# A change to a kernel

A Trainium2 kernel in raw Bass. Each change is traced through the code before it is run; then its result is given, and at the end why.

## The inputs

From the reference program:

~~~python
D_MODEL = 1024
BATCH = 1
SEQ = 2048
DEPTH = 1
D_MIX = D_MODEL
DN_WIDTH = D_MIX // 2
DN_HEADS = 4
DN_HEAD_DIM = DN_WIDTH // DN_HEADS
DN_CONV = 4
DN_CHUNK = 64
CF_WIDTH = D_MIX - DN_WIDTH
CF_KERNEL = 31
IN_COLS = 4 * DN_WIDTH + 2 * DN_HEADS + 2 * CF_WIDTH
N_GROUPS = 8
EXPERTS_PER_GROUP = 8
N_EXPERTS = N_GROUPS * EXPERTS_PER_GROUP
TOP_K = 2
D_EXPERT = D_MODEL // 2
MOE_BLOCK = 128
EPS = 1e-6
N_MOD = 6
kernel_name = "hybrid_deltanet_conformer_hmoe_block"
F32 = jnp.float32
_drawn_inputs = setup_inputs
def setup_inputs(seed: int = 0) -> dict:
    key = jax.random.key(seed)
    ks = jax.random.split(key, 32)
    L, D = DEPTH, D_MODEL
    nrm = lambda k, shape, s: jax.random.normal(k, shape, F32) * s
    gain = lambda k, shape: 1.0 + 0.02 * jax.random.normal(k, shape, F32)
    dt = jnp.exp(jax.random.uniform(ks[7], (L, DN_HEADS), F32) * (math.log(0.1) - math.log(1e-3)) + math.log(1e-3))
    return {
        "x": nrm(ks[0], (BATCH, SEQ, D), 1.0),
        "c": nrm(ks[1], (BATCH, D), 1.0),
        "w_ada": nrm(ks[2], (L, D, N_MOD * D), 0.5 * D ** -0.5),
        "b_ada": nrm(ks[3], (L, N_MOD * D), 0.02),
        "norm_pre_mix": gain(ks[4], (L, D)),
        "norm_post_mix": gain(ks[5], (L, D)),
        "w_in": nrm(ks[6], (L, D, IN_COLS), D ** -0.5),
        "dn_conv_w": nrm(ks[8], (L, DN_CONV, 3 * DN_WIDTH), DN_CONV ** -0.5),
        "dn_a_log": jnp.log(jax.random.uniform(ks[9], (L, DN_HEADS), F32, 1.0, 16.0)),
        "dn_dt_bias": dt + jnp.log(-jnp.expm1(-dt)),
        "dn_norm_w": gain(ks[10], (L, DN_HEAD_DIM)),
        "cf_pw1_b": nrm(ks[11], (L, 2 * CF_WIDTH), 0.02),
        "cf_dw_w": nrm(ks[12], (L, CF_KERNEL, CF_WIDTH), CF_KERNEL ** -0.5),
        "cf_dw_b": nrm(ks[13], (L, CF_WIDTH), 0.02),
        "cf_ln_w": gain(ks[14], (L, CF_WIDTH)),
        "cf_ln_b": nrm(ks[15], (L, CF_WIDTH), 0.02),
        "w_out": nrm(ks[16], (L, D_MIX, D), D_MIX ** -0.5),
        "norm_pre_ffn": gain(ks[17], (L, D)),
        "norm_post_ffn": gain(ks[18], (L, D)),
        "w_router_group": nrm(ks[19], (L, D, N_GROUPS), D ** -0.5),
        "b_router_group": nrm(ks[20], (L, N_GROUPS), 0.01),
        "w_router_expert": nrm(ks[21], (L, D, N_EXPERTS), D ** -0.5),
        "b_router_expert": nrm(ks[22], (L, N_EXPERTS), 0.01),
        "w_gate": nrm(ks[23], (L, N_EXPERTS, D, D_EXPERT), D ** -0.5),
        "w_up": nrm(ks[24], (L, N_EXPERTS, D, D_EXPERT), D ** -0.5),
        "w_down": nrm(ks[25], (L, N_EXPERTS, D_EXPERT, D), D_EXPERT ** -0.5),
    }
def setup_inputs(seed=0):
    import zlib
    import numpy as np
    out = dict(_drawn_inputs(seed))
    spreads = {}
    factors = {'cf_ln_b': 2.693, 'norm_post_ffn': 8.0, 'b_router_expert': 2.887}
    for name, (base, spread) in spreads.items():
        noise = np.random.default_rng([zlib.crc32(name.encode()), seed]).standard_normal(out[name].shape)
        drawn = base * np.exp(spread * noise) if base else spread * noise
        out[name] = __import__('jax').numpy.asarray(drawn.astype(out[name].dtype))
    for name, factor in factors.items():
        out[name] = (out[name] * factor).astype(out[name].dtype)
    return out
~~~

## The kernel

This version passes the check below. Parts that the changes do not touch are left out, as marked.

~~~python
import itertools
from contextlib import ExitStack
import numpy as np
import concourse.bass as bass
from concourse import mybir
from concourse.alu_op_type import AluOpType as ALU
P = 128
SEQ, D = 2048, 1024
NCH = SEQ // P
KD = D // P
HEADS, HD = 4, 128
DNW = HEADS * HD
# ... lines 13 to 23 left out
DE = 512
KE = DE // P
EPS = 1e-6
ROOT_D = float(D) ** 0.5
HB = P // 2
PAIRS = NE // 2
GROUPS, EACH = 11, 4
FULL = 9
LONG, SHORT = 2 * GROUPS, EACH * GROUPS
POS = LONG + SHORT
SHORTS = [j for j in range(SHORT) if j < EACH * FULL or j % EACH != EACH - 1]
QB = P // 4
STEPS = 2 * SEQ // HB + GROUPS + len(SHORTS) - GROUPS
I_START = POS
I_SHORT = I_START + LONG + 1
I_STEP = I_SHORT + SHORT
I_COLS = I_STEP + STEPS + 1
# ... lines 41 to 43 left out
ADA = 6 * D // 512
ADA_FIRST = 4
ADA_EARLY = ADA - 2
PT = 32
# ... lines 48 to 53 stand in the diff
SLOT = 3 * KD * DE
FORCED = float(1 << 18)
FIRST_RANK, LAST_RANK = GROUPS, NE - 1
F32, BF16, I32, U32 = mybir.dt.float32, mybir.dt.bfloat16, mybir.dt.int32, mybir.dt.uint32
# ... lines 58 to 64 left out
CH_LNW, CH_LNB = CH_DWB + CFG, CH_DWB + 2 * CFG
CH_COLS = CH_DWB + 3 * CFG
C_ID, C_UI, C_US, C_LS, C_ONE, C_LV = 0, 1, 2, 3, 4, 5
# ... lines 68 to 80 left out
    seen, at = {}, {}
    for h, half in BLOCKS:
        way = (side_at(src, h, half), side_at(dst, h, half))
        at[h, half] = (way[0], seen.get(way, 0))
# ... lines 85 to 94 left out
def build_mixer(nc, t, r, dram):
    sems = []
    with ExitStack() as own:
        def sb(name, shape, dt=F32):
            return own.enter_context(nc.sbuf_tensor(name, shape, dt))
        def sem(name):
            sems.append(nc.alloc_semaphore(name))
            return sems[-1]
# ... lines 103 to 114 left out
        x1 = sb("x1", [P, D])
# ... lines 116 to 154 left out
        def ps(name, shape):
            return own.enter_context(nc.psum_tensor(name, shape, F32))
# ... lines 157 to 168 left out
        (x_loaded, x_ss, x_var, x_rstd, xn_ready, xnT_ps, hT_ready) = map(sem, (
            "x_loaded", "x_ss", "x_var", "x_rstd", "xn_ready", "xnT_ps", "hT_ready"))
        (cfa_ps, cfb_ps, q_ps, k_ps, v_ps, z_ps) = map(sem, (
            "cfa_ps", "cfb_ps", "q_ps", "k_ps", "v_ps", "z_ps"))
        (cfa_evac, cfb_evac, q_evac, k_evac, v_evac, z_evac) = map(sem, (
            "cfa_evac", "cfb_evac", "q_evac", "k_evac", "v_evac", "z_evac"))
        halo_dn, halo_cf, glu_done, cf_tap, dn_tap, z_ready = map(sem, (
            "halo_dn", "halo_cf", "glu_done", "cf_tap", "dn_tap", "z_ready"))
        (ba_biased, ba_neg, ba_exp, ba_ln, beta_den, softplus, g_ready, gU_ready, dec_ps, gates_ps,
         dec_exp, gates_exp, EU_masked, EU_ready) = map(sem, (
            "ba_biased", "ba_neg", "ba_exp", "ba_ln", "beta_den", "softplus", "g_ready", "gU_ready",
            "dec_ps", "gates_ps", "dec_exp", "gates_exp", "EU_masked", "EU_ready"))
        (qkv_act, qk_sq, kr_ps, vr_ps, ssq_ps, ssn_ready, ssk_ready, ssk_eps, k_copied, kdec_ready,
         k_scale, sqk_ready, vs_ready, kk_ps, attn_ps, KT_ready, attnT_ready) = map(sem, (
            "qkv_act", "qk_sq", "k_rows_ps", "v_rows_ps", "ssq_ps", "ssn_ready", "ssk_ready", "ssk_eps",
            "k_copied", "kdec_ready", "k_scale", "sqk_ready", "vs_ready", "kk_ps", "attn_ps", "KT_ready", "attnT_ready"))
        (strict_ready, g0_ready, v0_ready, d0_ps, d0_ready, el_ps, v_ready, dn_ready, p6_ps, p6_ready, n6_ps,
         m_ready) = map(sem, (
            "strict_ready", "g0_ready_", "v0_ready", "d0_ps", "d0_ready", "elimination_ps", "v_ready_", "dn_ready",
            "p6_ps", "p6_ready", "n6_ps", "m_ready"))
        (kS_ps, eS_ready, x_ready, oS_ps, vn_ps, vn_ready, oa_ps, dS_ps, S_decayed, S_ready, o_step, o_ss, o_rs,
         o_gated, oT_ps, oT_ready) = map(sem, (
            "kS_ps", "eS_ready", "xv_ready", "oS_ps", "vn_ps", "vn_ready", "oa_ps", "dS_ps", "S_decayed", "S_ready",
            "o_step", "o_ss", "o_rs", "o_gated", "oT_ps", "oT_ready"))
        csum_half, csum_ready, vsum_half, vsum_ready = map(sem, (
            "channel_sum_half", "channel_sum", "square_sum_half", "square_sum"))
        (mean_ps, xc_ready, xc_sq, var_ps, lnr_var, lnr_ready, lnd_ready, lnr_ps, cfn_ready, cf_ready) = map(sem, (
            "mean_ps", "xc_ready", "xc_sq", "var_ps", "lnr_var", "lnr_ready", "lnd_ready", "lnr_ps", "cfn_ready",
            "cf_ready"))
        (xr_loaded, mix_ps, mix_ss, mix_var, mix_rstd, mix_normed, x1_ready, x1_ss, x1_var, x1_rstd,
         h2n_ready, x1_out, h2n_out, h2T_ps, h2T_ready, lg_ps, lg_ready, lg_out, o_den, consts_set) = map(sem, (
# ... lines 200 to 206 stand in the diff
        ONCE = {name: (signal, n + 1) for signal, names in (
            (vector_once, ("bias_cleared", "selc_set", "masks_placed", "masks_set", "adab_set", "params_set", "scale1_0", "scale1_1",
                           "scale2_0", "scale2_1", "early_tot", "picked", "first_ready", "h2T_late")),
            (tensor_once, ("adab_ps", "early_ps", "picked_ps")), (scalar_once, ("c_silu", "decay_exp")))
            for n, name in enumerate(names)}
        wa_in = [sem(f"w_ada_in{n}") for n in range(ADA_FIRST)]
        win_in = [sem(f"w_in_in{n}") for n in range(6)]
        wout_in = [sem("w_out_in0"), sem("w_out_in1")]
        ada_ps, part_read, sum_ps, sum_read, g2_out = map(sem, (
            "ada_ps", "ada_part_read", "ada_sum_ps", "ada_sum_read", "g2_out"))
        ident = t.cst[:, C_ID, :]
# ... lines 218 to 222 left out
        x1d = dram["x1"].rearrange("(n p) d -> n p d", p=P)
# ... lines 224 to 234 left out
        def _(sp):
# ... lines 236 to 238 left out
            def load_xr(i):
# ... lines 240 to 242 left out
                sp.dma_start(x1[:], chunk(xd, i)).then_inc(xr_loaded, 16)
            def stores(i):
                sp.wait_ge(x1_ready, i + 1)
                sp.dma_start(chunk(x1d, i), x1[:]).then_inc(x1_out, 16)
# ... lines 247 to 263 left out
            for n, (first, last) in enumerate(WIN_PARTS):
# ... lines 265 to 269 left out
                sp.dma_start(t.win[:, :, first:last], dram["w_in"][:, :, first:last]).then_inc(win_in[n], 16)
# ... lines 271 to 296 left out
            sp.dma_start(t.ids0, dram["ids"]).then_inc(early_in, 16)
# ... lines 298 to 310 left out
        def _(pe):
# ... lines 312 to 442 left out
            def first_transposes(i):
                pe.wait_ge(g0_ready, i + 1)
                pe.sem_inc(inverse_step, 1)
# ... lines 446 to 733 left out
        def _(act):
# ... lines 735 to 738 left out
            def front_hT(j, first=0, last=KD):
                act.wait_ge(xnT_ps, j + 1)
                act.wait_ge(z_ps, j)
                for k in range(first, last):
                    ins = act.activation(hT[:, k, :], pj[1 - k // 4][:, k % 4, :], ACT.Identity, bias=t.B1[:, k:k + 1],
                                         scale=t.A1[:, k:k + 1])
# ... lines 745 to 807 left out
            def ln_act(i, first=0, last=CFG, routed=None):
                act.wait_ge(cfn_ready, i + 1)
                act.wait_ge(lg_ps, i if routed is None else routed)
                for g in range(first, last):
                    ins = act.activation(mixT[:, HEADS + g, :], xc[:, g, :], ACT.Silu,
                                         bias=t.chp[:, CH_LNB + g:CH_LNB + g + 1],
                                         scale=t.chp[:, CH_LNW + g:CH_LNW + g + 1])
# ... lines 815 to 833 left out
            def last_p_evac(i):
                act.wait_ge(p6_ps, i + 1)
                act.wait_ge(n6_ps, i)
                act.activation(P6[rows(1), :, :], b5[rows(1), 0:2, :].rearrange("p a (b c) -> p (a b) c", b=2),
                               ACT.Copy, scale=-1.0).then_inc(p6_ready, 1)
# ... lines 839 to 850 left out
            def x1_squares(i):
                act.wait_ge(x1_ready, i + 1)
                act.activation(junk[:], x1[:], ACT.Square, accum_out=ss2).then_inc(x1_ss, 1)
            def h2(i, first=0, last=KD):
                act.wait_ge(h2T_ps, i + 1)
                for k in range(first, last):
                    ins = act.activation(mixT[:, k, :], wideT[:, k, :], ACT.Identity, bias=t.B2[:, k:k + 1],
                                         scale=t.A2[:, k:k + 1])
                if last == KD:
                    ins.then_inc(h2T_ready, 1)
            def h2_half(i):
                act.wait_ge(h2T_ps, i + 1)
                for k in range(KD // 2):
                    ins = act.activation(mixT[:, k, :], wideT[:, k, :], ACT.Identity, bias=t.B2[:, k:k + 1],
                                         scale=t.A2[:, k:k + 1])
                ins.then_inc(h2T_ready, 1)
            def h2_aside(i, first, last):
# ... lines 868 to 870 left out
                for k in range(first, last):
                    ins = act.activation(glut_zn[:, k, :], pj[k // 4][:, k % 4, :], ACT.Identity, bias=t.B2[:, k:k + 1],
                                         scale=t.A2[:, k:k + 1])
# ... lines 874 to 999 left out
            front_gates(0)
            front_hT(1)
            ada_evac(5)
# ... lines 1003 to 1012 stand in the diff
                pool.wait_ge(after, j + 1)
                pool.tensor_tensor(mid, src, eps_d, ALU.add).then_inc(var, 1)
                pool.wait_ge(var, j + 1)
# ... lines 1016 to 1076 left out
            def ln_rstd(i):
# ... lines 1078 to 1081 left out
                pool.tensor_tensor(lnd, ident, lnr[:].to_broadcast([P, P]), ALU.mult).then_inc(lnd_ready, 1)
# ... lines 1083 to 1148 left out
        def _(dve):
# ... lines 1150 to 1303 left out
            def h2(i):
# ... lines 1305 to 1400 left out
            def pick_first():
# ... lines 1402 to 1407 left out
                dve.tensor_scalar(first_at[0:NE, :], first_pick[0:NE, :], first_rank[0:NE, :], None, ALU.is_equal).then_inc(vector_once, 1)
            def place_first():
                dve.wait_ge(*ONCE["picked_ps"])
                dve.wait_ge(*ONCE["picked"])
                dve.tensor_copy(r.first[:], e_ids).then_inc(vector_once, 1)
# ... lines 1413 to 1453 left out
            LATE, FIRST_LATE, LAST_LATE = 27, 20, 30
# ... lines 1455 to 1457 left out
            dve.tensor_reduce(selc[:], ident[:, 0:P:PT], AXX, ALU.add).then_inc(vector_once, 1)
# ... lines 1459 to 1513 left out
def load_long(eng, r, dram, m, expert, u):
    dst = r.longdn[u][:] if m == 2 else r.longgu[u][:, m * KD:(m + 1) * KD, :]
    eng.dma_start(dst.rearrange("p k f -> p (k f)"), weights_of(dram, m, expert)).then_inc(r.long_in[m][u], 16)
# ... lines 1517 to 1523 left out
def routing_programs(r, t, dram):
    def sem(name):
        return t.ctx.enter_context(t.nc.semaphore(name))
# ... lines 1527 to 1543 left out
    ge, eq, ohg, sel, oh1, oh2, ew, gs, tot, W = c.ge, c.eq, c.ohg, c.sel, c.oh1, c.oh2, c.ew, c.gs, c.tot, c.W
# ... lines 1545 to 1556 left out
    dk2, rowf, stepf, idf = (in_slot(2, NCH) for _ in range(4))
# ... lines 1558 to 1566 left out
    step, shifted, gexp, need_e2, e2, m_ready, rank_ps, perm_ready, order_ps, diag_ready, base_ps = map(
        sem, ("route_step", "group_shifted", "group_exp", "gap_ready", "gap_exp", "choices_ready",
              "rank_ps", "perm_ready", "order_ps", "diag_ready", "base_ps"))
    where_ready, row_made, step_pool, step_dve, table_ps, rankers_set = map(sem, (
        "where_ready", "row_made", "step_made_pool", "step_made_dve", "table_ps", "rankers_set"))
    info_ready, ready = sem("info_ready"), sem("route_ready")
    begun_ready, short_ps = sem("begun_ready"), sem("short_ps")
    setup_set, counts_bf, sums_step, sums_ready = map(sem, ("setup_set", "counts_in_bf16", "sums_step", "sums_ready"))
# ... lines 1575 to 1581 left out
    away = in_slot(len(turns_act), STEPS + 2)
    negid = in_slot(2, NCH)
    step_away, step_act, negid_set = sem("steps_away_made"), sem("step_made_act"), sem("minus_id_set")
    def route_sync(sp):
        sp.wait_ge(info_ready, 1)
        short = short_expert(sp, r, 1)
        for m in range(3):
            sp.wait_ge(r.short_in[m], 16)
# ... lines 1590 to 1595 stand in the diff
        pool.memset(rank_at[:], -1.0)
        for row, (narrow, half, wide) in ((widths, (QB, HB, P - QB)), (recips, (128.0, 64.0, 128.0 / 3)), (least, (1.0, 1.0, 1.0)),
                                          (lane_of, (AT_WIDTH, 2 * AT_WIDTH, 3 * AT_WIDTH + AT_ROW))):
            long, short = in_groups(row)
            pool.memset(long[:, :, 0], float(wide))
            pool.memset(long[:, :, 1], float(half) + (2.0 * AT_ROW if row is lane_of else 0.0))
            pool.memset(short[:, :, 0], float(narrow))
            pool.memset(short[:, 0:FULL, 1:], float(half))
            pool.memset(short[:, FULL:, 1:EACH - 1], float(half))
            pool.memset(short[:, FULL:, EACH - 1], 0.0 if row is least else float(half))
# ... lines 1606 to 1608 left out
        pool.memset(lanes[:, FULL:, EACH - 1], -float(AT_STEP)).then_inc(setup_set, 1)
# ... lines 1610 to 1617 left out
        pool.memset(r.xg[:], 0.0).then_inc(r.cleared, 1)
# ... lines 1619 to 1625 left out
        pool.wait_ge(ready, 1)
        pool.wait_ge(r.cleared, 1)
        pool.indirect_dma_start(out=r.xg[:], out_offset=None, in_=dram["h2"],
                                in_offset=bass.IndirectOffsetOnAxis(ap=r.tok[:, 0:1], axis=0),
                                bounds_check=SEQ - 1, oob_is_err=False).then_inc(r.x_in, 16)
    def route_scalar(act):
# ... lines 1632 to 1637 left out
        for a, places in enumerate(ACT_AT):
            own_turns = [(a * len(places) + m, PIECE * a + n) for m, n in enumerate(places)]
            for m, n in own_turns:
                act.activation(away[:, m, :], srow[:], ACT.Abs, bias=stepf[:, n // NCH, n % NCH:n % NCH + 1],
                               scale=-1.0).then_inc(step_away, 1)
            for m, n in own_turns:
                act.wait_ge(step_away, m + 1)
                act.activation(stepoh[:, n, :], away[:, m, :], ACT.Relu, bias=idf[:, n // NCH, n % NCH:n % NCH + 1],
                               scale=negid[:, n // NCH, n % NCH:n % NCH + 1]).then_inc(step_act, 1)
    def route_tensor(pe):
# ... lines 1648 to 1657 left out
        for half in range(2):
# ... lines 1659 to 1664 left out
        pe.matmul(ip[0:1, POS:POS + STEPS + 1], begun[:], t.cst[:, C_ID, 0:STEPS + 1], start=True, stop=True).then_inc(short_ps, 1)
# ... lines 1666 to 1669 left out
        for n in range(2 * NCH):
# ... lines 1671 to 1673 left out
            if n in turns_pool:
                pe.wait_ge(step_pool, turns_pool.index(n) + 1)
            elif n in turns_act:
                pe.wait_ge(step_act, turns_act.index(n) + 1)
            else:
                pe.wait_ge(step_dve, turns_dve.index(n) + 1)
# ... lines 1680 to 1683 left out
    def route_vector(dve):
        count = [0]
        def then(ins):
            count[0] += 1
            ins.then_inc(step, 1)
            dve.wait_ge(step, count[0])
# ... lines 1690 to 1712 left out
        dve.tensor_scalar(perm[0:NE, :], rank_at[0:NE, :], rankcol[0:NE, :], None,
                          ALU.is_equal).then_inc(perm_ready, 1)
        dve.wait_ge(order_ps, 1)
        dve.wait_ge(perm_ready, 1)
        dve.tensor_copy(r.info[0:1, 0:POS], ip[0:1, 0:POS]).then_inc(info_ready, 1)
# ... lines 1718 to 1741 left out
        dve.tensor_copy(r.info[0:1, I_START:I_SHORT], starts[0:1, :]).then_inc(info_ready, 1)
        dve.tensor_copy(r.info[0:1, I_SHORT:I_STEP], from_one[0:1, LONG:]).then_inc(info_ready, 1)
# ... lines 1744 to 1748 left out
        dve.tensor_scalar(r.info[0:1, I_STEP:I_STEP + STEPS + 1], ip[0:1, POS:POS + STEPS + 1], -1.0, None, ALU.add).then_inc(info_ready, 1)
# ... lines 1750 to 1773 left out
        dve.scalar_tensor_tensor(rowf[:], done_rows, float(QB), ranki[:], ALU.mult, ALU.add).then_inc(where_ready, 1)
        dve.wait_ge(where_ready, 1)
        rows_of = rowf[:].rearrange("p k t -> p (k t)")
        def row_onehots(first):
            dve.tensor_tensor(rowoh[:, first:first + PIECE, :], over_heads(rowio[:], PIECE),
                              over_cols(rows_of[:, first:first + PIECE], P), ALU.is_equal).then_inc(row_made, 1)
# ... lines 1780 to 1783 left out
        for first in range(0, 2 * NCH, PIECE):
            row_onehots(first)
            for n in turns_dve:
                if first <= n < first + PIECE:
# ... lines 1788 to 1792 left out
        then(dve.reciprocal(r.wts[:, :, 0], gs))
        then(dve.tensor_tensor(r.wts[:, :, 1], r.wts[:, :, 0], ew, ALU.mult))
        dve.wait_ge(info_ready, 4)
        dve.wait_ge(table_ps, 1)
        then(dve.tensor_scalar(free[:], tb[:, 0:STEPS + 2], 0.0, float(FREE_ROW + 1), ALU.is_equal, ALU.mult))
        then(dve.scalar_tensor_tensor(r.ids[:].bitcast(I32), tb[:, 0:STEPS + 2], -1.0, free[:], ALU.add, ALU.add))
# ... lines 1799 to 1807 stand in the diff
            return own.enter_context(nc.sbuf_tensor(name, shape, dt))
        def sem(name):
            return t.ctx.enter_context(nc.semaphore(name))
        xg, xT = r.xg, t.scratch[:, 0:D].rearrange("p (k c) -> p k c", k=KD)
        y, hs = t.scratch[:, D:2 * D], t.scratch[:, 2 * D:2 * D + DE]
        hT = t.scratch[:, 2 * D + DE:2 * D + 2 * DE].rearrange("p (k c) -> p k c", k=KE)
        gcol, scol = r.gcol, sb("scatter_rows", [P, 1], U32)
        gu_ps, x_ps, y_ps = (own.enter_context(nc.psum_tensor(n, [P, 2, DE], F32)) for n in ("gate_up_ps", "xT_ps", "y_ps"))
# ... lines 1816 to 1818 left out
        hp = own.enter_context(nc.psum_tensor("hidT_ps", [P, KE, P], F32))
        yp = [y_ps[:, n, :] for n in range(2)]
        moe_ps = [gu_ps, x_ps, y_ps]
        cleared, gcol_set, x_in = r.cleared, r.gcol_set, r.x_in
        (scol_set, y_out, xT_ps, xT_ready, gate_done, up_done, silu_done, hid_ready,
         hidT_done, hidT_ready, y0_done, y1_done, y0_ready, y1_ready) = map(sem, (
            "scatter_rows_set", "y_out", "xT_done", "xT_ready", "gate_done",
            "up_done", "silu_done", "hid_ready", "hidT_done", "hidT_ready", "y0_done", "y1_done", "y0_ready",
# ... lines 1827 to 1832 stand in the diff
        junk2 = xT[:].rearrange("p k c -> p (k c)")
# ... lines 1834 to 1849 stand in the diff
        x1d = dram["x1"].rearrange("(n p) d -> p n d", p=P)
        od = dram["out"].rearrange("o (n p) d -> (o n) p d", p=P)
        ident = t.cst[:, C_ID, :]
        SIDES = ((slice(0, QB), (slice(QB, HB), slice(HB, HB + QB), slice(HB + QB, P))), (slice(0, HB), (slice(HB, P),)))
        def start_of(eng, a):
            return eng.value_load(r.info[0:1, bass.ds(a + I_START, 1)], min_val=0, max_val=STEPS)
        def end_of(eng, a):
# ... lines 1857 to 1863 stand in the diff
            route_sync(sp)
            freed = (gate_done, up_done, y1_done)
            def behind(n, following, next_short, v, a=None, u=None):
                end = sp.value_load(r.info[0:1, bass.ds(following + I_SHORT, 1)], min_val=1, max_val=STEPS)
                short = short_expert(sp, r, next_short)
                if a is not None:
                    last, long = end_of(sp, a), long_expert(sp, r, a + 2)
                for m in range(3):
                    sp.wait_ge(r.short_in[m], 16 * (n + 2))
                    sp.wait_ge(freed[m], end)
                    if a is not None:
                        sp.wait_ge(freed[m], last)
# ... lines 1876 to 1881 left out
            with sp.Fori(0, FULL - 1) as g:
# ... lines 1883 to 1886 left out
            for n in range(EACH * (FULL - 1), len(SHORTS) - 2):
                g, e = divmod(SHORTS[n], EACH)
                u = 0 if e == 0 else 1 if SHORTS[n + 1] // EACH > g else None
                if u is not None and 2 * g + u + 2 < LONG:
# ... lines 1891 to 1915 stand in the diff
            route_gpsimd(pool)
            info_known(pool)
            steps = steps_of(pool)
            def gather(s):
                pool.wait_ge(x_in, 16 * s)
                pool.wait_ge(xT_ps, 2 * s)
                pool.tensor_copy(gcol[:], r.tok[:, bass.ds(s, 1)]).then_inc(gcol_set, 1)
                pool.wait_ge(gcol_set, s)
                pool.wait_ge(cleared, 1)
                pool.indirect_dma_start(out=xg[:], out_offset=None, in_=dram["h2"],
                                        in_offset=bass.IndirectOffsetOnAxis(ap=gcol[:], axis=0),
                                        bounds_check=s + (SEQ - 1), oob_is_err=False).then_inc(x_in, 16)
            def scatter(s):
                pool.wait_ge(y_out, 16 * s)
                pool.tensor_copy(scol[:], r.ids[:, bass.ds(s, 1)]).then_inc(scol_set, 1)
                pool.wait_ge(scol_set, s + 1)
                pool.wait_ge(y0_ready, s + 1)
                pool.wait_ge(y1_ready, s + 1)
                pool.wait_ge(cleared, 1)
# ... lines 1935 to 1944 stand in the diff
            pool.wait_ge(y_out, 16 * steps)
            pool.wait_ge(hp_set, 1)
            for n in range(NCH):
                c = slice(n, n + 1)
# ... lines 1949 to 1951 left out
                pool.tensor_tensor(crs[:, c], cvar[:, c], hp2[:, 0:1], ALU.pow).then_inc(rs_done, 1)
        @block.tensor
        def _(pe):
            def x_transposes(s, half):
                if half == 0:
                    pe.wait_ge(x_in, 16 * (s + 1))
# ... lines 1958 to 1961 left out
                mm.then_inc(xT_ps, 1)
# ... lines 1963 to 2002 left out
            with pe.Fori(0, LONG // 2) as i:
                for u in range(2):
                    first, end = start_of(pe, 2 * i + u), end_of(pe, 2 * i + u)
# ... lines 2006 to 2016 left out
                        down(s, u, v, 0)
                        down(s, u, v, 1)
            for n in range(BUSY_LAST):
# ... lines 2020 to 2032 stand in the diff
        def _(act):
            def x_evac(s):
                act.wait_ge(xT_ps, 2 * (s + 1))
                act.wait_ge(up_done, s)
                for k in range(KD):
                    ins = act.activation(xT[:, k, :], xp[k // 4][:, k % 4, :], ACT.Identity,
                                         bias=t.B2[:, k:k + 1], scale=t.A2[:, k:k + 1])
                ins.then_inc(xT_ready, 1)
            def x_evac_first():
                act.wait_ge(xT_ps, 1)
                for k in range(KD // 2):
                    ins = act.activation(xT[:, k, :], xp[0][:, k, :], ACT.Identity, bias=t.B2[:, k:k + 1], scale=t.A2[:, k:k + 1])
# ... lines 2045 to 2049 left out
            def hid_evac(s):
                act.wait_ge(hidT_done, s + 1)
                act.wait_ge(y1_done, s)
                for k in range(0, KE, 2):
                    act.copy(hT[:, k:k + 2, :], hp[:, k:k + 2, :]).then_inc(hidT_ready, 1)
            def steps_of_expert(i, u):
                with act.Fori(start_of(act, 2 * i + u), end_of(act, 2 * i + u)) as s:
# ... lines 2057 to 2059 left out
            route_scalar(act)
            info_known(act)
            x_evac_first()
            with act.Fori(0, LONG // 2) as i:
                for u in range(2):
                    steps_of_expert(i, u)
            for u in range(2):
                for m in range(3):
# ... lines 2068 to 2079 stand in the diff
                if n in ON_PE:
                    a = ON_PE.index(n)
                    act.wait_ge(moe, a + 1)
# ... lines 2083 to 2089 stand in the diff
                if n in ON_PE and a + 4 < len(ON_PE):
                    weigh(a + 4)
                if n + 2 in IN_ROWS:
                    weigh_row(IN_ROWS.index(n + 2))
        @block.vector
        def _(dve):
            route_vector(dve)
            dve.wait_ge(xT_ps, 2)
# ... lines 2098 to 2102 left out
            steps = steps_of(dve)
            with dve.Fori(0, steps) as s:
# ... lines 2105 to 2107 left out
                for half in range(2):
                    dve.wait_ge(y_done[half], s + 1)
                    dve.wait_ge(y_out, 16 * s)
                    dve.tensor_copy(y[:, half * 512:(half + 1) * 512], yp[half]).then_inc(y_ready[half], 1)
# ... lines 2112 to 2126 stand in the diff
                if n + 1 < NCH:
                    gate_moe(n + 1)
                if n + 2 in IN_ROWS:
# ... lines 2130 to 2137 stand in the diff
def row_tiles(scratch, *sizes):
    ends = list(itertools.accumulate(sizes))
    assert ends[-1] <= EARLY * NR
    return [scratch[:, end - n:end] for n, end in zip(sizes, ends)]
def choice_tiles(scratch):
    at = [0]
    def part(*shape):
        size = 1
        for n in shape:
# ... lines 2147 to 2157 left out
    c.ge, c.eq, c.ohg, c.sel, c.oh1, c.oh2, c.sel2 = (part(NCH, NG) for _ in range(7))
    c.gm, c.gs, c.m1, c.m2, c.ix, c.ew = (part(NCH) for _ in range(6))
    c.io8, c.tot, c.wts = part(2, NG), part(NE), part(NCH, 2)
    c.ids, c.tok = part(STEPS + 2), part(STEPS + 2)
# ... lines 2162 to 2168 left out
def choose_group(dve, then, c, at, shifted=None):
# ... lines 2170 to 2180 left out
def choose_experts(dve, then, c, at, gap_ready=None):
# ... lines 2182 to 2193 left out
def build(nc, dram):
    with ExitStack() as ctx:
        def sb(where, name, shape, dt=F32):
            return where.enter_context(nc.sbuf_tensor(name, shape, dt))
        t, r = Tiles(), Tiles()
        t.ctx, t.nc = ctx, nc
# ... lines 2200 to 2206 left out
        r.first = sb(ctx, "first_experts", [1, 2], I32)
        r.long_in = [[ctx.enter_context(nc.semaphore(f"long_{n}0"))] for n in ("gate", "up", "down")]
        r.short_in = [ctx.enter_context(nc.semaphore(f"short_{n}")) for n in ("gate", "up", "down")]
# ... lines 2210 to 2214 left out
        with ExitStack() as mix:
# ... lines 2216 to 2221 left out
            t.rbias = sb(mix, "rbias", [P, NR])
            t.wr = sb(mix, "wr", [P, KD, NR])
            t.win = t.home[:, 0:WIN_COLS].rearrange("p (k c) -> p k c", k=KD)
            t.wout = t.home[:, WIN_COLS:WIN_COLS + WOUT_COLS].rearrange("p (k c) -> p k c", k=KD)
# ... lines 2226 to 2232 stand in the diff
        with ExitStack() as wts:
            r.xg, r.gcol = sb(wts, "xg", [P, D]), sb(wts, "gather_rows", [P, 1], U32)
            r.slot1, r.G2 = sb(wts, "long1", [P, SLOT]), sb(wts, "G2", [P, D])
            r.longgu.append(r.slot1[:, 0:2 * KD * DE].rearrange("p (k f) -> p k f", f=DE))
            r.longdn.append(r.slot1[:, 2 * KD * DE:SLOT].rearrange("p (k f) -> p k f", f=D))
            build_experts_and_combine(nc, r, t, dram)
def _constants():
# ... lines 2240 to 2242 left out
    cst = np.stack(mats, axis=1).astype(np.float32)
# ... lines 2244 to 2249 left out
    tok = np.arange(NCH)[None, :] * P + np.arange(P)[:, None]
    ids = np.stack([2 * tok, 2 * tok + 1], axis=2).astype(np.int32)
    return {"cst": cst, "io8": io8, "iop": iop, "ids": ids, "rkc": rkc}
def kernel(**inputs):
# ... lines 2254 to 2273 left out
    arrays, dram = {}, {}
    for n, v in feeds.items():
        v = np.ascontiguousarray(v)
        arrays[f"in_{n}_dram"] = v
        dram[n] = nc.dram_tensor(f"in_{n}_dram", v.shape, mybir.dt.from_np(v.dtype), kind="ExternalInput").ap()
    for n, shape, dt in (("x1", (SEQ, D), F32), ("h2", (SEQ, D), F32), ("y", (2 * SEQ, D), F32),
                         ("lg", (NCH, P, NR), F32), ("g2", (1, D), F32), ("table", (P * (STEPS + 2), 1), U32)):
        dram[n] = nc.dram_tensor(f"{n}_dram", shape, dt, kind=SCRATCH).ap()
    dram["out"] = nc.dram_tensor("out_0_dram", (1, SEQ, D), F32, kind="ExternalOutput").ap()
# ... lines 2283 to 2285 left out
~~~

## The check

Each version is built for the chip and then run in the instruction-level simulator with its race detector on. The run must end, and the outputs must be finite and agree with the reference within bounds. A version can fail by a data race, a semaphore race, a deadlock, NaN or inf, wrong values, a read of memory that it has not written, or a refusal by the build. The simulator fills memory that was never written with NaN and refuses most reads of bytes that still belong to an earlier tile.

## Change 1, to the kernel above

~~~diff
--- before.py
+++ after.py
@@ -48,6 +48,7 @@
 RANK_BITS, STEP_BITS, WIDTH_BITS = 11, 7, 2
 AT_STEP, AT_WIDTH, AT_ROW = 1 << RANK_BITS, 1 << (RANK_BITS + STEP_BITS), 1 << (RANK_BITS + STEP_BITS + WIDTH_BITS)
 FREE_ROW = 1 << 14
+LATE = 4
 BUSY_TABLE, BUSY_FIRST, BUSY_ROWS, BUSY_LAST = 10, 7, 1, 10
 SCRATCH = "Internal"
 WIN_COLS, WOUT_COLS, LATE_COLS = KD * IN_COLS, KD * D, 2 * QKVG * P + KD * P
@@ -200,7 +201,7 @@
             "xr_loaded", "mix_ps", "mix_ss", "mix_var", "mix_rstd", "mix_normed", "x1_ready", "x1_ss",
             "x1_var", "x1_rstd", "h2n_ready", "x1_out", "h2n_out", "h2T_ps", "h2T_ready", "lg_ps",
             "lg_ready", "lg_out", "o_den", "consts_set"))
-        inverse_step = sem("inverse_step")
+        inverse_step, y_filled = sem("inverse_step"), sem("y_filled")
         choice_step, early_in = sem("choice_step"), sem("early_logits_in")
         params_in, rows_in, late_in, bias_in, vector_once, tensor_once, scalar_once = map(sem, (
             "params_in", "rows_in", "late_params_in", "bias_in", "vector_once", "tensor_once", "scalar_once"))
@@ -1003,10 +1004,12 @@
             front_decays(0)
             turn(0, False, True, True)
             act.wait_ge(sum_read, ADA_EARLY)
+            act.dma_start(dram["y"][2 * (SEQ - LATE * P):2 * SEQ], dram["x"][0:2 * LATE * P]).then_inc(y_filled, 16)
             with act.Fori(1, NCH - 2) as i:
                 turn(i, True, True, True)
             turn(NCH - 2, True, True, False)
             last_turn(NCH - 1)
+            act.wait_ge(y_filled, 16)
         @block.gpsimd
         def _(pool):
             def rsqrt_row(src, mid, dst, after, var, done, j):
@@ -1590,6 +1593,7 @@
             load_short(sp, r, dram, m, short, 1)
         sp.wait_ge(info_ready, 4)
         sp.wait_ge(r.x_in, 16)
+        sp.wait_ge(ready, 2)
     def route_gpsimd(pool):
         pool.memset(starts[:, 0:1], 0.0)
         pool.memset(srow[:, 0:1], 0.0)
@@ -1799,9 +1803,17 @@
         dve.tensor_scalar(r.tok[:].bitcast(I32), r.ids[:].bitcast(I32), 1, None,
                           ALU.logical_shift_right).then_inc(ready, 1)
         dve.wait_ge(ready, 1)
+        in_last = t.c.eq.rearrange("p t g -> p (t g)")[:, 0:2 * LATE].rearrange("p (k t) -> p k t", k=2)
+        late_rows = slice(NCH - LATE, NCH)
+        dve.tensor_scalar(r.info[0:1, I_COLS:I_COLS + 1], starts[0:1, LONG:LONG + 1], -1.0, None, ALU.add)
+        then(dve.tensor_scalar(in_last, stepf[:, :, late_rows], 1.0, starts[:, LONG:LONG + 1], ALU.add, ALU.is_equal))
+        then(dve.scalar_tensor_tensor(in_last, rowf[:, :, late_rows], -float(FREE_ROW), in_last, ALU.add, ALU.mult))
+        dve.tensor_scalar(r.last_row[:].bitcast(I32), in_last, float(FREE_ROW), None, ALU.add).then_inc(ready, 1)
     def info_known(eng):
         eng.wait_ge(info_ready, 4)
-    return route_sync, route_gpsimd, route_scalar, route_tensor, route_vector, info_known
+    def last_rows_known(eng):
+        eng.wait_ge(ready, 2)
+    return route_sync, route_gpsimd, route_scalar, route_tensor, route_vector, info_known, last_rows_known
 def build_experts_and_combine(nc, r, t, dram):
     with ExitStack() as own:
         def sb(name, shape, dt=F32):
@@ -1827,6 +1839,7 @@
             "y1_ready"))
         y_done, y_ready = (y0_done, y1_done), (y0_ready, y1_ready)
         G2, hp2 = r.G2, sb("half_pow2", [P, 2])
+        r.last_row = sb("last_step_row", [P, 2, LATE], U32)
         css, cvar, crs = (sb(n, [P, NCH]) for n in ("css", "cvar", "crs"))
         diags = [[ap[:, n:n + P] for n in range(k, k + 2 * P, P)] for ap in (hs[:], hT[:].rearrange("p k c -> p (k c)"))
                  for k in (0, 2 * P)]
@@ -1834,16 +1847,24 @@
         spare = [r.longgu[1][:], r.longdn[1][:], r.shortgu[:, 1], r.shortdn[:, 1], r.shortgu[:, 0]]
         yy = [flat[:, n:n + 2 * D].rearrange("p (k d) -> p k d", k=2)
               for flat in (ap.rearrange("p k f -> p (k f)") for ap in spare) for n in range(0, flat.shape[1], 2 * D)]
-        npf = yy[-1][:, 0, :]
+        LATE_BLOCKS = list(range(NCH - LATE, NCH))
+        ORDER = LATE_BLOCKS + list(range(NCH - LATE))
+        def y_here(eng, n):
+            eng.wait_ge(y_in[n], 16)
+            if n in LATE_BLOCKS:
+                eng.wait_ge(y_mended[n], 32)
         x1_homes = [ap.rearrange("p k f -> p (k f)").rearrange("p (n d) -> p n d", d=D)
                     for ap in (r.longgu[0][:], r.longdn[0][:], r.shortdn[:, 0])]
         x1 = [home[:, n, :] for home in x1_homes for n in range(home.shape[1])]
+        npf = x1[ORDER[-1]]
         g2_in, g2_scaled, hp_set, x1_in, diag_set, moe, ss_done, var_done, rs_done, scaled, added, stored = map(sem, (
             "g2_in", "g2_scaled", "half_pow_set", "x1_in", "diag_set", "moe_ready", "c_ss", "c_var", "c_rstd",
             "c_scaled", "c_added", "c_stored"))
         first_half = sem("first_xT_half")
         y_in = [sem(f"cy_in{n}") for n in range(NCH)]
         weighted, summed = sem("row_weighted"), sem("rows_summed")
+        y_kept, none_set = sem("last_step_kept"), sem("last_columns_set")
+        y_mended = {n: sem(f"cy_mended{n}") for n in LATE_BLOCKS}
         IN_ROWS = [n for n in range(NCH) if n % 5 == 3]
         ON_PE = [n for n in range(NCH) if n not in IN_ROWS]
         yd = dram["y"].rearrange("(n p k) d -> n p k d", p=P, k=2)
@@ -1857,7 +1878,9 @@
             return eng.value_load(r.info[0:1, bass.ds(a + (I_START + 1), 1)], min_val=1, max_val=STEPS)
         def steps_of(eng):
             return eng.value_load(r.info[0:1, I_START + LONG:I_START + LONG + 1], min_val=LONG, max_val=STEPS)
-        route_sync, route_gpsimd, route_scalar, route_tensor, route_vector, info_known = routing_programs(r, t, dram)
+        def last_step(eng):
+            return eng.value_load(r.info[0:1, I_COLS:I_COLS + 1], min_val=LONG - 1, max_val=STEPS)
+        route_sync, route_gpsimd, route_scalar, route_tensor, route_vector, info_known, last_rows_known = routing_programs(r, t, dram)
         block = own.enter_context(nc.Block())
         @block.sync
         def _(sp):
@@ -1891,25 +1914,29 @@
                     behind(n, SHORTS[n + 1], SHORTS[n + 2], n % 2, 2 * g + u, u)
                 else:
                     behind(n, SHORTS[n + 1], SHORTS[n + 2], n % 2)
-            def load_x1(n, first):
-                sp.dma_start(x1_homes[n], x1d[:, first:first + x1_homes[n].shape[1], :]).then_inc(x1_in, 16)
+            def load_x1(n, first, many):
+                sp.dma_start(x1_homes[n][:, 0:many, :], x1d[:, first:first + many, :]).then_inc(x1_in, 16)
             sp.wait_ge(y1_done, end_of(sp, LONG - 2))
-            load_x1(0, 0)
-            load_x1(1, KD)
-            sp.wait_ge(y1_done, sp.value_load(r.info[0:1, I_SHORT + SHORTS[-1]:I_SHORT + SHORTS[-1] + 1], min_val=1, max_val=STEPS))
-            load_x1(2, KD + KE)
+            load_x1(0, 0, KD)
+            load_x1(1, KD, KE - 1)
             sp.dma_start(G2[:], dram["g2"].to_broadcast([P, D])).then_inc(g2_in, 16)
             sp.dma_start(npf, dram["rows"][:, R_NPF:R_NPF + D].to_broadcast([P, D])).then_inc(g2_in, 16)
+            sp.wait_ge(y1_done, sp.value_load(r.info[0:1, I_SHORT + SHORTS[-1]:I_SHORT + SHORTS[-1] + 1], min_val=1, max_val=STEPS))
+            load_x1(2, KD + KE, KE)
+            sp.wait_ge(y_out, 16 * last_step(sp))
+            for n in LATE_BLOCKS:
+                sp.dma_start(yy[n], yd[n]).then_inc(y_in[n], 16)
             for m in range(3):
                 sp.wait_ge(r.short_in[m], 16 * len(SHORTS))
             sp.wait_ge(y_out, 16 * steps_of(sp))
-            for n in range(NCH):
-                if n == NCH - 1:
+            for n in ORDER[LATE:]:
+                if n == ORDER[-1]:
                     sp.wait_ge(g2_scaled, 1)
+                    sp.dma_start(x1[n], x1d[:, n, :]).then_inc(x1_in, 16)
                 sp.dma_start(yy[n], yd[n]).then_inc(y_in[n], 16)
             for n in range(NCH):
                 sp.wait_ge(added, n + 1)
-                sp.dma_start(od[n], yy[n][:, 0, :]).then_inc(stored, 16)
+                sp.dma_start(od[ORDER[n]], yy[ORDER[n]][:, 0, :]).then_inc(stored, 16)
             sp.wait_ge(stored, 16 * NCH)
         @block.gpsimd
         def _(pool):
@@ -1935,10 +1962,41 @@
                 pool.indirect_dma_start(out=dram["y"], out_offset=bass.IndirectOffsetOnAxis(ap=scol[:], axis=0),
                                         in_=y[:], in_offset=None,
                                         bounds_check=s + (2 * SEQ - 1), oob_is_err=False).then_inc(y_out, 16)
+            def gather_none():
+                pool.wait_ge(x_in, 16 * (steps + 1))
+                pool.wait_ge(xT_ps, 2 * (steps + 1))
+                pool.tensor_copy(gcol[:], r.tok[:, bass.ds(steps + 1, 1)]).then_inc(none_set, 1)
+                pool.wait_ge(none_set, 1)
+                pool.indirect_dma_start(out=xg[:], out_offset=None, in_=dram["h2"],
+                                        in_offset=bass.IndirectOffsetOnAxis(ap=gcol[:], axis=0),
+                                        bounds_check=SEQ - 1, oob_is_err=False).then_inc(x_in, 16)
+            def scatter_last():
+                pool.wait_ge(y_out, 16 * last)
+                pool.wait_ge(y0_ready, steps)
+                pool.wait_ge(y1_ready, steps)
+                pool.tensor_copy(scol[:], r.ids[:, bass.ds(steps - 1, 1)]).then_inc(none_set, 1)
+                pool.wait_ge(none_set, 2)
+                pool.indirect_dma_start(out=dram["y"][0:2 * (SEQ - LATE * P)], out_offset=bass.IndirectOffsetOnAxis(ap=scol[:], axis=0),
+                                        in_=y[:], in_offset=None,
+                                        bounds_check=2 * (SEQ - LATE * P) - 1, oob_is_err=False).then_inc(y_out, 16)
+            def last_rows(n):
+                pool.wait_ge(y_in[n], 16)
+                for k in range(2):
+                    pool.indirect_dma_start(out=yy[n][:, k, :], out_offset=None, in_=dram["h2"],
+                                            in_offset=bass.IndirectOffsetOnAxis(
+                                                ap=r.last_row[:, k, n - LATE_BLOCKS[0]:n - LATE_BLOCKS[0] + 1], axis=0),
+                                            bounds_check=P - 1, oob_is_err=False).then_inc(y_mended[n], 16)
             gather(1)
-            with pool.Fori(0, steps) as s:
+            last_rows_known(pool)
+            last = last_step(pool)
+            with pool.Fori(0, last) as s:
                 gather(s + 2)
                 scatter(s)
+            gather_none()
+            scatter_last()
+            pool.wait_ge(y_kept, 16)
+            for n in LATE_BLOCKS:
+                last_rows(n)
             pool.memset(hp2[:, 0:1], -0.5)
             pool.memset(hp2[:, 1:2], D * EPS).then_inc(hp_set, 1)
             pool.wait_ge(x_in, 16 * (steps + 2))
@@ -2020,13 +2078,14 @@
                 pe.matmul(hp[:].rearrange("p k c -> p (k c)"), ident, t.cst[:, C_UI:C_UI + 4, :], start=True, stop=True)
             pe.wait_ge(xT_ready, steps_of(pe) + 1)
             for a, n in enumerate(ON_PE):
+                at = ORDER[n]
                 pe.wait_ge(diag_set, 2 * (a + 1))
-                pe.wait_ge(y_in[n], 16)
+                y_here(pe, at)
                 if a > 2:
                     pe.wait_ge(scaled, ON_PE[a - 3] + 1)
                 for half in range(2):
                     for k in range(2):
-                        mm = pe.matmul(moe_ps[a % 3][:, half, :], diags[a % 4][k], yy[n][:, k, half * 512:(half + 1) * 512],
+                        mm = pe.matmul(moe_ps[a % 3][:, half, :], diags[a % 4][k], yy[at][:, k, half * 512:(half + 1) * 512],
                                        start=(k == 0), stop=(k == 1))
                 mm.then_inc(moe, 1)
         @block.scalar
@@ -2068,12 +2127,17 @@
                     act.wait_ge(r.long_in[m][u], 16 * (LONG // 2))
             def weigh(a):
                 for k in range(2):
-                    act.activation(diags[a % 4][k], ident, ACT.Identity, scale=r.wts[:, ON_PE[a], k:k + 1]).then_inc(diag_set, 1)
+                    act.activation(diags[a % 4][k], ident, ACT.Identity, scale=r.wts[:, ORDER[ON_PE[a]], k:k + 1]).then_inc(diag_set, 1)
             def weigh_row(b):
-                n = IN_ROWS[b]
-                act.wait_ge(y_in[n], 16)
+                n = ORDER[IN_ROWS[b]]
+                y_here(act, n)
                 act.activation(yy[n][:, 0, :], yy[n][:, 0, :], ACT.Identity, scale=r.wts[:, n, 0:1]).then_inc(weighted, 1)
-            act.wait_ge(y1_done, steps_of(act))
+            steps = steps_of(act)
+            act.wait_ge(x_in, 16 * (steps + 2))
+            act.wait_ge(y0_ready, steps)
+            act.wait_ge(y1_ready, steps)
+            act.dma_start(dram["h2"][0:P], y[:]).then_inc(y_kept, 16)
+            act.wait_ge(y1_done, steps)
             for a in range(4):
                 weigh(a)
             for n in range(NCH):
@@ -2083,7 +2147,7 @@
                     total = moe_ps[a % 3][:].rearrange("p k c -> p (k c)")
                 else:
                     act.wait_ge(summed, IN_ROWS.index(n) + 1)
-                    total = yy[n][:, 0, :]
+                    total = yy[ORDER[n]][:, 0, :]
                 if n > 0:
                     act.wait_ge(ss_done, n)
                 act.activation(junk2, total, ACT.Square, accum_out=css[:, n:n + 1]).then_inc(ss_done, 1)
@@ -2112,15 +2176,15 @@
             dve.wait_ge(g2_in, 32)
             dve.scalar_tensor_tensor(G2[:], G2[:], ROOT_D, npf, ALU.mult, ALU.mult).then_inc(g2_scaled, 1)
             def sum_rows(b):
-                n = IN_ROWS[b]
+                n = ORDER[IN_ROWS[b]]
                 dve.wait_ge(weighted, b + 1)
-                dve.wait_ge(y_in[n], 16)
+                y_here(dve, n)
                 dve.scalar_tensor_tensor(yy[n][:, 0, :], yy[n][:, 1, :], r.wts[:, n, 1:2], yy[n][:, 0, :], ALU.mult,
                                          ALU.add).then_inc(summed, 1)
             def gate_moe(n):
                 dve.wait_ge(ss_done, n + 1)
-                total = moe_ps[ON_PE.index(n) % 3][:].rearrange("p k c -> p (k c)") if n in ON_PE else yy[n][:, 0, :]
-                dve.tensor_tensor(yy[n][:, 1, :], total, G2[:], ALU.mult).then_inc(scaled, 1)
+                total = moe_ps[ON_PE.index(n) % 3][:].rearrange("p k c -> p (k c)") if n in ON_PE else yy[ORDER[n]][:, 0, :]
+                dve.tensor_tensor(yy[ORDER[n]][:, 1, :], total, G2[:], ALU.mult).then_inc(scaled, 1)
             dve.wait_ge(g2_scaled, 1)
             gate_moe(0)
             for n in range(NCH):
@@ -2130,8 +2194,9 @@
                     sum_rows(IN_ROWS.index(n + 2))
                 dve.wait_ge(scaled, n + 1)
                 dve.wait_ge(rs_done, n + 1)
-                dve.wait_ge(x1_in, 48)
-                dve.scalar_tensor_tensor(yy[n][:, 0, :], yy[n][:, 1, :], crs[:, n:n + 1], x1[n], ALU.mult,
+                dve.wait_ge(x1_in, 48 if n < NCH - 1 else 64)
+                out = yy[ORDER[n]]
+                dve.scalar_tensor_tensor(out[:, 0, :], out[:, 1, :], crs[:, n:n + 1], x1[ORDER[n]], ALU.mult,
                                          ALU.add).then_inc(added, 1)
 class Tiles:
     pass
@@ -2226,7 +2291,7 @@
             t.late = t.home[:, WIN_COLS + WOUT_COLS:].rearrange("p (g c) -> p g c", c=P)
             build_mixer(nc, t, r, dram)
         r.ids, r.tok, r.wts = t.c.ids.bitcast(U32), t.c.tok.bitcast(U32), t.c.wts
-        r.info = sb(ctx, "info", [1, I_COLS], I32)
+        r.info = sb(ctx, "info", [1, I_COLS + 1], I32)
         for n, signals in zip(("gate", "up", "down"), r.long_in):
             signals.append(ctx.enter_context(nc.semaphore(f"long_{n}1")))
         r.cleared, r.gcol_set, r.x_in = (ctx.enter_context(nc.semaphore(n)) for n in ("xg_cleared", "gather_rows_set", "x_in"))
~~~

### Trace

1. The diff, in order.
- Module constant `LATE = 4`.
- Mixer: semaphore `y_filled`. The scalar queue copies `dram["x"][0:1024]` into `dram["y"]` rows 3072 to 4095 and waits at the end.
- `route_sync`: an extra wait `ready` 2.
- `route_vector`: writes `r.info` column `I_COLS` and `r.last_row`, borrowing 8 columns of `c.eq`.
- `r.last_row` [128, 2, 4], `ORDER` = 12..15 then 0..11, `y_here`, `npf` moved to `x1[11]`, semaphores `y_kept`, `none_set`, `y_mended`.
- Sync: `load_x1` takes a count, late blocks load early, block 11 of `x1` loads by itself on `x1_in`.
- Pool: loop shortened by one trip, then `gather_none`, `scatter_last`, `last_rows`.
- PE, scalar and vector combine: reindexed through `ORDER`; `x1_in` waits of 48 or 64.
- `info` grows one column.

2. Does `LATE` in the mixer's scalar block resolve to 4? The assignment `LATE, FIRST_LATE, LAST_LATE = 27, 20, 30` sits inside the mixer's vector function, so it is local there. The scalar function reads the module's 4: 3072 to 4096 is 1024 rows, equal to the source. Closed.

3. Is the fill ordered before the scatters? The scalar engine waits `y_filled` 16 at the end of its mixer program, before the mixer's block ends, and the scatters belong to the later block. The fill gives late rows defined bytes before an early read. The block's exit is not printed in detail, and nothing shows the expert block starting before the scalar engine ends the mixer.

4. New vector instructions. The first writes `starts[LONG] - 1` into `info[I_COLS]`. `I_STEP + STEPS + 1` equals `I_COLS`, so the old table ends just before it and the enlarged tile holds it. The `then` calls wait between dependent operations. Row values: `(stepf + 1) == total` gives 1 or 0; `(rowf - 16384) * flag + 16384` gives the row or 16384. That matches `bounds_check=P - 1`, which skips 16384. The final instruction increments `ready` to 2, after the vector queue's earlier ones; ScalarE and VectorE queues are strict FIFO by the Trainium skill's PSUM page, and the `info` write is followed by two `then` waits in any case.

5. Can a weight load overwrite `stepf` or `rowf` while they are still read? The new `sp.wait_ge(ready, 2)` sits at the end of `route_sync`, ahead of the later long loads. The pool waits `ready` 2 before `last_step` and before `last_row` is used. The allocation lines of `in_slot` are left out; the wait covers the sync engine's loads after it.

6. Gather counts. Take `steps` = 70, `last` = 69. The routing gather is 0, then `gather(1)`, and the loop issues 2 to 70: 71 gathers, `x_in` 1136. `gather_none` waits 16*71 = 1136 and `xT_ps` 142, copies column 71, and brings `x_in` to 1152 = 16*72, the value the scalar engine and the pool wait for. `tok` has `STEPS + 2` columns, so 71 is inside. Closed by the arithmetic.

7. Scatter counts. The loop does 0 to 68, `y_out` 1104. `scatter_last` waits 1104 and `y0_ready`, `y1_ready` 70, then writes only rows below 3072; `y_out` reaches 1120. `none_set` is 1 after the gather copy and 2 here, each waited at once. The sync engine reads late blocks after `y_out` 1104, in rows 3072 upward, disjoint from the last scatter. Closed.

8. Is `h2[0:P]` free when overwritten? The scalar engine waits `x_in` 1152, so all gathers have landed; `y0_ready` and `y1_ready` 70 mean `y` holds the last step. The mending gathers wait `y_kept` 16 and `y_in[n]` 16. Two gathers add 32 to `y_mended[n]`, and readers wait 32. No value below the total is used.

9. Are `yy[12..15]` free at the early load? They lie in `shortgu[:, 0]`. `SHORTS` has 42 entries (39 and 43 dropped), so the last, index 41, sits in slot 1. Before the loads the sync engine waits `y1_done` up to the start of `SHORTS[-1]`, so slot 0 has been consumed. `x1[12..15]` in `shortdn[:, 0]` has the same guard.

10. `npf` in `x1[11]`: the fourth D-wide piece of `longdn[0]`. `load_x1(1, KD, KE - 1)` fills only 8 to 10. `npf` is read by the vector engine, which raises `g2_scaled`; only then is block 11 loaded there. The bytes are ordered.

11. Count on `x1_in`. Increments: `load_x1(0, 0, KD)`, `load_x1(1, KD, KE - 1)`, `load_x1(2, KD + KE, KE)`, then `sp.dma_start(x1[n], ...)` for block 11, 16 each, 64 in total. Before the change three loads gave 48, and the only wait was 48, the whole sum. Now the vector engine waits `48 if n < NCH - 1 else 64`.

Question: can 48 be met by the fourth load? The sync engine issues the fourth after `g2_scaled`, `y_out` and the `short_in` waits; none is on `x1_in`. `g2_scaled` follows `g2_in` 32, which counts only the `G2` and `npf` loads. Nothing makes the third load land before the fourth is issued.

12. Could the vector's first wait of 48 precede the fourth issue? `g2_scaled` is raised before `gate_moe(0)` and so before that wait. The fourth can be in flight while the wait stands. For example 16 + 16 + 8 + 8 = 48, with part of blocks 12 to 15 still absent, and trip 0 reads `x1[12]`. The Trainium skill's DMA page says DMAs of one issuing engine do not complete in FIFO order, and that two in flight on one semaphore can satisfy a wait before the earlier has landed. The same kernel guards this elsewhere: `behind` waits `short_in` 16*(n + 2) before its next loads. Here no such line exists.

13. Remaining places. Positions in `crs`, `css`, `scaled`, `added` and `ss_done` stay numbered by place, while `yy`, `x1`, `wts` and stores use `ORDER`; `od[ORDER[n]]` pairs with `yy[ORDER[n]]`. The pool's mending precedes `hp2` and waits only on sync and scalar work that does not need `rs_done`, so no cycle appears.

14. Weighing. Values, counts, slots and the reuse of `h2` and `y` hold together. The one open fault is the intermediate wait of 48 on `x1_in` with a fourth, unordered increment. It does not hang and in practice the third load probably lands long before, so a detector of semaphore races is what would meet it. The forecast is a semaphore race.

Verdict before the run: it fails with a semaphore race (chance of passing: 22 in 100).

### Result

The version passed the check. It also gave the right result on a Trainium2 chip.

## Why change 1 passed

A near version produced NaN or inf:

~~~text
NonfiniteError: y_dram has 4096 nan elements, 1.5625%
~~~

From that version to this one (the hunks that bear on the fault; 6 others are left out):

~~~diff
--- before.py
+++ after.py
@@ -202,5 +202,5 @@
             "x1_var", "x1_rstd", "h2n_ready", "x1_out", "h2n_out", "h2T_ps", "h2T_ready", "lg_ps",
             "lg_ready", "lg_out", "o_den", "consts_set"))
-        inverse_step = sem("inverse_step")
+        inverse_step, y_filled = sem("inverse_step"), sem("y_filled")
         choice_step, early_in = sem("choice_step"), sem("early_logits_in")
         params_in, rows_in, late_in, bias_in, vector_once, tensor_once, scalar_once = map(sem, (
@@ -1005,8 +1005,10 @@
             turn(0, False, True, True)
             act.wait_ge(sum_read, ADA_EARLY)
+            act.dma_start(dram["y"][2 * (SEQ - LATE * P):2 * SEQ], dram["x"][0:2 * LATE * P]).then_inc(y_filled, 16)
             with act.Fori(1, NCH - 2) as i:
                 turn(i, True, True, True)
             turn(NCH - 2, True, True, False)
             last_turn(NCH - 1)
+            act.wait_ge(y_filled, 16)
         @block.gpsimd
         def _(pool):
~~~

The easiest break was the early read. The sync engine loads `yy[n]` from `yd[n]` for `LATE_BLOCKS` after `sp.wait_ge(y_out, 16 * last_step(sp))`. The last step's rows of those blocks are never scattered to `dram["y"]`, since `scatter_last` writes only rows below 3072. Those rows get defined bytes from `act.dma_start(dram["y"][2 * (SEQ - LATE * P):2 * SEQ], dram["x"][0:2 * LATE * P])`. `act.wait_ge(y_filled, 16)` at the mixer's end keeps the fill from overwriting later scatters. `last_rows` then replaces the filler, and `y_here` holds readers until `y_mended[n]` is 32.

The near version lacks the `y_filled` semaphore, the fill and its wait. Its message counts 4096 NaN as 1.5625%, so the array read has 262144 elements, which is 256 x 1024: one block of `yd`. The NaN elements make four rows, likely four last-step rows of one late block; the block is not named. The deciding rule comes from the check: memory never written holds NaN. If `last_rows` in the near version is as printed here, it would also replace these rows, so harm on a chip is unlikely (not run).

The trace in hindsight. Step 12 went wrong. Step 11 is true: its total is 64, and nothing makes the third load land before the fourth is issued. Step 12 is also right that no wait on `x1_in` stands before the fourth load ("Here no such line exists"), but it assumed that the vector engine could reach its wait of 48 with the third `x1_in` load in flight. Before it, `gate_moe(0)` waits `ss_done` 1, which needs `moe` 1, which needs `y_here(pe, at)` for block 12. The sync queue issues that block's load after `load_x1(2, KD + KE, KE)`. Both have 128 partitions outermost, so by the skill's DMA page each uses 16 engines. Each semaphore increment lands only after that engine's earlier writes. `y_in[12]` at 16 therefore means all three `x1` loads and their increments have landed, so 48 is already reached and the fourth load cannot stand in for the third. The passing version does not have this fault. Whether the checker uses the same rule is not shown. The shared-semaphore warning quoted in step 12 is real, but another wait covers it here. Step 3 judged the fill correctly, without naming the NaN it prevents. Step 14's ranking falls with step 12.

To carry over. When a DMA load is added to a semaphore that is waited on below its new total, trace what the waiting engine has already waited for, including a later load on the same queue over the same 16 engines. When a DRAM block is read before its last scatter, check that every row has been written.
